# Two-layer diffusion transformer with attention, convolution and feed-forward branches

A Trainium2 kernel in Tile, and a series of changes to it. Each change is traced through the code, then its result is given.

The kernel keeps the residual in eight tiles `R` and runs two layers, each a feed-forward part, a middle part of attention plus convolution, and a second feed-forward part. The weights in `ws` stream from HBM through `rawp`, are split into high and low float32r parts in `whp` and `wlp`, and nearly every product with them is three matmuls into one of eight PSUM banks. Nearly all activations share 62 buffers of one tag in `slots`, some of them reused as rings by `cycle`. In the middle part a loop over head pairs issues scores, softmax, transposes and value products, while the generator `fill` feeds in queries, gates and merges and `cv` feeds in convolution taps. Tile orders reads and writes of a tile as the code traces them and gives slots of a tag in the order of first writes.

## The inputs

The reference program's inputs, by name, type and shape:

~~~text
x: float32 [1, 256, 1024]
c: float32 [1, 1024]
ctx: float32 [1, 256, 1024]
c_ctx: float32 [1024]
w_ada: float32 [2, 1024, 9216]
b_ada: float32 [2, 9216]
norm_g: float32 [2, 3, 1024]
w_ffn1_gu: float32 [2, 1024, 5632]
w_ffn1_down: float32 [2, 2816, 1024]
w_ffn2_gu: float32 [2, 1024, 5632]
w_ffn2_down: float32 [2, 2816, 1024]
w_in: float32 [2, 1024, 5376]
b_gate: float32 [2, 3072]
na_rpb: float32 [2, 6, 15, 31]
sw_sink: float32 [2, 6]
conv_dw_w: float32 [2, 31, 256]
conv_dw_b: float32 [2, 256]
conv_ln_g: float32 [2, 256]
conv_ln_b: float32 [2, 256]
w_out_a: float32 [2, 384, 1024]
w_out_b: float32 [2, 384, 1024]
w_out_c: float32 [2, 256, 1024]
w_out: float32 [2, 1024, 1024]
final_g: float32 [1024]
~~~

## The kernel

This version passes the check below. Parts that the changes do not touch are left out, as marked.

~~~python
from collections import deque
from contextlib import ExitStack
from itertools import cycle
import numpy as np
import concourse.bass as bass
import concourse.tile as tile
from concourse import mybir
from concourse._compat import with_exitstack
F32 = mybir.dt.float32
F32R = mybir.dt.float32r
AF = mybir.ActivationFunctionType
ALU = mybir.AluOpType
AX = mybir.AxisListType
P = 128
D = 1024
KD = 8
NX = 256
NT = 512
DEPTH = 2
DFF = 2816
KF = 22
GRID_W = 64
WIN_W = 16
HD = 64
CONV_W = 31
CPAD = CONV_W // 2
EPS = 1e-6
NEG = -1e30
NMOD = 9
MT = NMOD * KD
QSCALE = HD ** -0.5
QA, KA, VA, QB, KB, VB, U, GT = 0, 384, 768, 1152, 1536, 1664, 1792, 2304
QB_ORDER = (0, 3, 1, 4, 2, 5)
V_C = 0
V_BADA = V_C + 2 * KD
V_NG = V_BADA + DEPTH * MT
V_FG = V_NG + DEPTH * 3 * KD
V_BG = V_FG + KD
V_CW = V_BG + DEPTH * 24
V_CB = V_CW + DEPTH * 2 * CONV_W
V_LG = V_CB + DEPTH * 2
V_LB = V_LG + DEPTH * 2
V_SK = V_LB + DEPTH * 2
V_N = V_SK + DEPTH * 6
C_COS = 0
C_SIN = C_COS + NX
C_MSW = C_SIN + NX
C_N = C_MSW + 3 * NX
SEG = NX + 2 * CPAD
PH_N = C_N + 2 * 2 * SEG
NQ = NX + 2
WB, WS = 8, 4
W_AHEAD = 3
N_AFTER = 300
N_EARLY = 2
N_WT = DEPTH * (2 * (2 * KF * KD + KD * KF) + 42 * KD + KD * (3 + 3 + 2) + KD * KD)
ADA_W = (KF - 2) * 2 * KD + 6 * KF
ADA_END = (48, 88, 128)
N_ADA = DEPTH * MT - 16
N_SLOTS = 62
LOOKAHEAD = 1
N_TAP = 3
N_TB = 2
N_RAWP = 4
N_WLP = 7
N_WHP = 8
N_YF = 1
N_ROT = 2
N_PF = 4
N_PT = 8
N_POOL = 2
CV_V = (1, 1)
CV_PACE = (2, 2)
EARLY = (7, 16)
N_FIRST = {0: 3, 1: 7, 2: 5}
@with_exitstack
def dit_block_kernel(ctx, tc, xT, vec, ident_d, const, crow, gfin, rpb, ws, ada0, adaT, out):
    nc = tc.nc
    cpool = ctx.enter_context(tc.tile_pool(name="cpool", bufs=1))
    rawp = ctx.enter_context(tc.tile_pool(name="rawp", bufs=N_RAWP))
    whp = ctx.enter_context(tc.tile_pool(name="whp", bufs=N_WHP))
    wlp = ctx.enter_context(tc.tile_pool(name="wlp", bufs=N_WLP))
    slots = ctx.enter_context(tc.tile_pool(name="slots", bufs=N_SLOTS))
    small = ctx.enter_context(tc.tile_pool(name="small", bufs=8))
    psum = ctx.enter_context(tc.tile_pool(name="psum", bufs=8, space=bass.MemoryType.PSUM))
    plan = []
    uid = [0]
    def nm(s):
        uid[0] += 1
        return f"{s}_{uid[0]}"
    def S(dt=F32, name="s"):
        return slots.tile([P, 2 * NQ], dt, tag="s", name=nm(name))
    def S2(name):
        return S(F32R, name + "h"), S(F32R, name + "l")
    def ring(n, dt, name):
        return cycle([S(dt, name) for _ in range(n)])
    def PS(name="ps"):
        return psum.tile([P, NT], F32, tag="ps", name=nm(name))
    def f32(ap):
        return ap.bitcast(F32)
    def split(hi, lo, src):
        nc.scalar.activation(out=hi, in_=src, func=AF.Copy)
        nc.vector.tensor_tensor(out=lo, in0=src, in1=f32(hi), op=ALU.subtract)
    hx, hc = slice(0, NX), slice(NX, NT)
    half = (hx, hc)
    vt = cpool.tile([P, V_N], F32, name="vt")
    nc.scalar.dma_start(vt, vec)
    R = [cpool.tile([P, NT], F32, name=f"R{k}") for k in range(KD)]
    for k in range(KD):
        nc.sync.dma_start(R[k], xT[:, k, :])
    ident = cpool.tile([P, P], F32, name="ident")
    nc.scalar.dma_start(ident, ident_d)
    ones = cpool.tile([P, P], F32, name="ones")
    nc.vector.memset(ones, 1.0)
    onesC = cpool.tile([P, P], F32, name="onesC")
    nc.vector.memset(onesC, 1.0 / 256)
    oneD = cpool.tile([P, 1], F32, name="oneD")
    nc.vector.memset(oneD, 1.0 / D)
    eps = cpool.tile([P, 1], F32, name="eps")
    nc.vector.memset(eps, EPS)
    pick = cpool.tile([4, 2], F32, name="pick")
    nc.vector.tensor_tensor(out=pick, in0=ident[:4, 0:2], in1=ident[:4, 2:4], op=ALU.add)
    spare = cpool.tile([P, 1], F32, name="spare")
    junk = cpool.tile([P, NT], F32, name="junk")
    cs = S(name="cs")[:, :KD * 32].rearrange("p (k s) -> p k s", s=32)
    nc.gpsimd.memset(cs, 0.0)
    nc.scalar.activation(
        out=cs[:, :, 0:2], in_=vt[:, V_C:V_C + 2 * KD].rearrange("p (k s) -> p k s", s=2), func=AF.Silu
    )
    def phase():
        return cpool.tile([P, PH_N], F32, tag="phase", name=nm("phase"))
    mod, modA, modG = [], [], []
    for l in range(DEPTH):
        mod.append(cpool.tile([P, MT, 2], F32, name=f"mod{l}"))
        modA.append(cpool.tile([P, 3, KD, 2], F32, name=f"modA{l}"))
        modG.append(cpool.tile([P, 3, KD, 2], F32, name=f"modG{l}"))
    def shift(l, br, k, s):
        return mod[l][:, 3 * br * KD + k, s:s + 1]
    def mod_chunk(l, ch, ks=slice(0, KD)):
        br, what = divmod(ch, 3)
        n = ks.stop - ks.start
        src = mod[l][:, ch * KD + ks.start:ch * KD + ks.stop, :]
        if what == 1:
            tmp = small.tile([P, KD, 2], F32, tag="modt", name=nm("modt"), bufs=2)
            nc.vector.tensor_scalar(out=tmp[:, :n], in0=src, scalar1=1.0, scalar2=None, op0=ALU.add)
            o = V_NG + (l * 3 + br) * KD
            nc.vector.tensor_tensor(
                out=modA[l][:, br, ks], in0=tmp[:, :n],
                in1=vt[:, o + ks.start:o + ks.stop].unsqueeze(2).to_broadcast([P, n, 2]), op=ALU.mult,
            )
        elif what == 2:
            nc.vector.tensor_scalar(
                out=modG[l][:, br], in0=src, scalar1=0.5, scalar2=None, op0=ALU.mult
            )
    def ada_load(ch, h):
        raws = [S(name="araw") for _ in range(KD)]
        for k in range(KD):
            nc.sync.dma_start(raws[k][:, :NT], ada0[ch, h, k])
        return raws
    def ada_first(ch, raws):
        for h in range(2):
            pa = PS("ada")
            for k in range(KD):
                raw = raws[h][k]
                for j in range(4):
                    nc.tensor.matmul(
                        pa[32 * j:32 * j + 32, :P], cs[:, k, :], raw[:, j * P:(j + 1) * P],
                        start=(k == 0), stop=(k == KD - 1),
# ... lines 169 to 172 left out
            nc.vector.tensor_copy(sa[:, :P], pa[:, :P])
            pt = PS("adat")
            nc.tensor.transpose(pt[:, :P], sa[:, :P], ident)
            ks = slice(4 * h, 4 * h + 4)
            o = V_BADA + ch * KD
# ... lines 178 to 184 left out
    class Ada:
        def __init__(self):
            self.n = 0
            self.rows = None
        def enter(self, late):
            self.rows = phase()[:, :2 * D].rearrange("p (s k) -> p s k", s=2)
            nc.vector.tensor_copy(self.rows[:, 0, 0:1], late)
            nc.gpsimd.dma_start(self.rows, crow.unsqueeze(0).to_broadcast([P, 2, D]))
            nc.scalar.activation(out=self.rows, in_=self.rows, func=AF.Silu)
        def run(self, n):
            for _ in range(n):
                l, t = divmod(self.n + 16, MT)
                if t % KD == 0:
                    self.acc = small.tile([P, KD, 2, 2], F32, tag="macc", name=nm("macc"), bufs=2)
                raw = rawp.tile([P, D], F32, tag="raw", name=nm("araw"))
                nc.sync.dma_start(raw, adaT[self.n])
                for s in range(2):
                    for h in range(2):
                        c = slice(h * NT, (h + 1) * NT)
                        nc.vector.tensor_tensor_reduce(
                            out=junk, in0=raw[:, c], in1=self.rows[:, s, c], scale=1.0, scalar=0.0,
                            op0=ALU.mult, op1=ALU.add, accum_out=self.acc[:, t % KD, s, h:h + 1],
                        )
                self.n += 1
                if t % KD == KD - 1:
                    c = slice(t + 1 - KD, t + 1)
                    m = mod[l][:, c, :]
                    nc.vector.tensor_tensor(out=m, in0=self.acc[..., 0], in1=self.acc[..., 1], op=ALU.add)
                    o = V_BADA + l * MT
                    nc.vector.tensor_tensor(
                        out=m, in0=m, in1=vt[:, o + c.start:o + c.stop].unsqueeze(2).to_broadcast([P, KD, 2]),
                        op=ALU.add,
                    )
                    mod_chunk(l, t // KD)
    ada = Ada()
    class Stream:
        def __init__(self):
            self.pos = 0
            self.made = 0
            self.ahead = 0
            self.blks = deque()
            self.raws = deque()
            self.loaded = 0
        def load(self):
            raw = rawp.tile([P, WB * P], F32, tag="raw", name=nm("raw"))
            nc.sync.dma_start(raw, ws[self.loaded])
            self.raws.append(raw)
            self.loaded += 1
        def make(self):
            o = self.made % WB * P
            if o == 0:
                if not self.raws:
                    self.load()
                self.raw = self.raws.popleft()
            hi = whp.tile([P, WS * P], F32R, tag="wh", name=nm("wh"))
            lo = wlp.tile([P, WS * P], F32R, tag="wl", name=nm("wl"))
            split(hi, lo, self.raw[:, o:o + WS * P])
            self.made += WS
            self.blks.append((hi, lo))
        def one(self, name, l, r, c):
            i = self.pos
            self.pos += 1
            plan.append((name, l, r, c))
            if i % WS == 0:
                if i:
                    self.blks.popleft()
                while self.made < min(i + (1 + self.ahead) * WS, N_WT):
                    self.make()
            o = (i % WS) * P
            return self.blks[0][0][:, o:o + P], self.blks[0][1][:, o:o + P]
        def col(self, name, l, c, n=KD):
            return [self.one(name, l, k * P, c) for k in range(n)]
        def wide(self, name, l, r, cs):
            o = (self.pos % WS) * P
            for c in cs:
                self.one(name, l, r, c)
            n = len(cs)
            return self.blks[0][0][:, o:o + n * P], self.blks[0][1][:, o:o + n * P]
    W = Stream()
    def mm3(ps, w, x, start, stop):
        (wh, wl), (xh, xl) = w, x
        nc.tensor.matmul(ps, wh, xh, start=start, stop=False)
        nc.tensor.matmul(ps, wh, xl, start=False, stop=False)
        nc.tensor.matmul(ps, wl, xh, start=False, stop=stop)
    def steps(ps, wts, xs, sl):
        n = len(wts)
        for k in range(n):
            mm3(ps[:, sl], wts[k], (xs[k][0][:, sl], xs[k][1][:, sl]), k == 0, k == n - 1)
            yield
    def gemm(*a):
        for _ in steps(*a):
            pass
    def inv_root(groups, nt, unit):
        pt = PS("sums")
        for t in range(nt):
            for i, g in enumerate(groups):
                nc.tensor.matmul(
                    pt[:, t:t + 1], g[:, t * P:(t + 1) * P], unit, start=i == 0, stop=i == len(groups) - 1
                )
        sd = small.tile([P, 4], F32, tag="sd", name=nm("sd"), bufs=2)
        nc.scalar.activation(out=sd[:, :nt], in_=pt[:, :nt], func=AF.Sqrt, bias=eps)
        nc.vector.reciprocal(out=sd[:, :nt], in_=sd[:, :nt])
        return sd
    def inv_rms(groups, nq, unit, out, new=S):
        nt = nq // P
        sd = inv_root(groups, nt, unit)
        dg = new(name="diag")
        for t in range(nt):
            nc.vector.tensor_scalar(
                out=dg[:, t * P:(t + 1) * P], in0=ident, scalar1=sd[:, t:t + 1], scalar2=None, op0=ALU.mult
            )
        yield
        pb = PS("rstd")
        nc.tensor.matmul(pb[:, :nq], ones, dg[:, :nq], start=True, stop=True)
        rs = new(name="rs")
        nc.scalar.activation(out=rs[:, :nq], in_=pb[:, :nq], func=AF.Copy)
        out.append(rs)
    class Norm:
        def __init__(self, l, br, sets):
            self.l, self.br, self.sets = l, br, sets
            self.nq = NX * len(sets)
            self.n_first = N_FIRST[len(sets)]
            self.Q = [None] * KD
            self.sq = None
            self.rs = None
            self.H = None
        def square(self, k, eng=None):
            full = slice(0, self.nq)
            sq = S(name="sq")
            nc.scalar.activation(out=sq[:, full], in_=R[k][:, full], func=AF.Square)
            if k == 0:
                self.sq = sq
                return
            if eng is None:
                eng = nc.vector if k == KD - 1 else nc.gpsimd
            a = self.sq
            eng.tensor_tensor(out=a[:, full], in0=a[:, full], in1=sq[:, full], op=ALU.add)
        def scale(self, k):
            l, br, n = self.l, self.br, len(self.sets)
            qh, ql = S2("q")
            for s in self.sets:
                A = modA[l][:, br, k, s:s + 1]
                q = slice(NQ * s, NQ * s + NX)
                nc.scalar.activation(out=qh[:, q], in_=R[k][:, half[s]], func=AF.Identity, scale=A)
                nc.vector.scalar_tensor_tensor(
                    out=ql[:, q], in0=R[k][:, half[s]], scalar=A, in1=f32(qh[:, q]),
# ... lines 331 to 337 left out
        def tile(self, k):
            self.square(k)
            self.scale(k)
# ... lines 341 to 366 left out
        def on_q(self, ps, w, k, s):
            q = slice(NQ * s, NQ * (s + 1))
            mm3(ps[:, :NQ], w[k], (self.Q[k][0][:, q], self.Q[k][1][:, q]), k == 0, k == KD - 1)
        def parts(self, p):
            out = []
            t = S(name="fs")
            for s in self.sets:
                b = small.tile([P, 1], F32, tag="fb", name=nm("fb"), bufs=16)
                nc.vector.tensor_copy(b, p[s][:, NX:NX + 1])
                sl = half[s]
                nc.vector.tensor_tensor(out=t[:, sl], in0=p[s][:, :NX], in1=self.rs[:, sl], op=ALU.mult)
                out.append((t[:, sl], sl, b))
            return out
# ... lines 380 to 407 left out
    def traced():
        return len(nc.cur_bb.bb.instructions)
    def in_order(begin, end, n):
        prev = {}
        for j, i in enumerate(list(nc.cur_bb.bb.instructions)[begin:end + n], begin):
            if i.engine in prev:
                tc.add_manual_dep(i, prev[i.engine], mybir.DependencyInfo(
                    mybir.DependencyClass.NoSync, mybir.DependencyReason.DATA), reason="in_order")
            if j < end:
                prev[i.engine] = i.name
    class FirstNorm(Norm):
        def scale(self, k):
            qh, ql = S2("q")
            for s in self.sets:
                A, sl = modA[0][:, 0, k, s:s + 1], half[s]
                nc.scalar.activation(out=qh[:, sl], in_=R[k][:, sl], func=AF.Identity, scale=A)
                nc.vector.scalar_tensor_tensor(
                    out=ql[:, sl], in0=R[k][:, sl], scalar=A, in1=f32(qh[:, sl]),
                    op0=ALU.mult, op1=ALU.subtract,
                )
            self.Q[k] = (qh, ql)
        def first(self, fns, n):
            self.begin = traced()
            return self.blocks(fns)
        def done(self):
            in_order(self.begin, self.end, N_AFTER)
        def blocks(self, fns):
            wts, pss, gens, res = [], [], [], []
            def block():
                wts.append(fns[len(wts)]())
                pss.append(PS("f"))
                gens.append(steps(pss[-1], wts[-1], self.Q, slice(0, NT)))
            def go(gen, n=1):
                for _ in range(n):
                    next(gen, None)
# ... lines 443 to 486 left out
            bb = cpool.tile([P, KD, 4], F32R, name="bb")
# ... lines 488 to 505 left out
            sb = small.tile([P, 2 * n], F32, tag="sb", name=nm("sb"), bufs=1)
# ... lines 507 to 513 left out
    def residual(l, br, f, ps, sets):
        for s in sets:
            nc.vector.scalar_tensor_tensor(
                out=R[f][:, half[s]], in0=ps[:, half[s]], scalar=modG[l][:, br, f, s:s + 1], in1=R[f][:, half[s]],
                op0=ALU.mult, op1=ALU.add,
            )
    def project(l, br, name, xs, sets, nxt, bg=lambda f: 0):
        for f in range(KD):
            ps = PS("pr")
            gemm(ps, W.col(name, l, f * P, len(xs)), xs, slice(0, NX * len(sets)))
            residual(l, br, f, ps, sets)
            nxt(f)
            if f == KD - 2:
                nc.scalar.activation(out=spare, in_=R[f][:, 0:1], func=AF.Sqrt, bias=eps, scale=0.0)
            ada.run(bg(f))
    def ffn(l, br, norm, nxt, ada_end=None):
# ... lines 530 to 539 left out
        def bg(i):
            if not ada_end or i < 2:
                return 0
            at = min(i - 1, KF - 2) * 2 * KD + max(i + 1 - KF, 0) * KF
            return n0 + (ada_end - n0) * min(at, ADA_W) // ADA_W - ada.n
        G = []
# ... lines 546 to 578 left out
    def middle(l, norm, nxt):
# ... lines 580 to 584 left out
        nu = 2 if last else 3
        def pair(name):
            if not last:
                return S2(name)
            t = S(F32R, name)
            return t[:, hx], t[:, hc]
# ... lines 591 to 597 left out
        def w_in(c):
            return W.col("w_in", l, c)
# ... lines 600 to 620 left out
        H = norm.H
        def block(c, sl):
            ps = PS("b")
            for _ in steps(ps, w_in(c), H, sl):
                yield
            return ps
        def now(gen):
            while True:
                try:
                    next(gen)
                except StopIteration as e:
                    return e.value
        pg = now(block(U + 256 + P, qs))
        sg = S(name="sg")
        nc.scalar.activation(out=sg[:, qs], in_=pg[:, qs], func=AF.Tanh, scale=0.5)
        pu = now(block(U + P, qs))
        nc.vector.scalar_tensor_tensor(
            out=hp[:, 1, :nst, CPAD:CPAD + NX],
            in0=sg[:, qs].rearrange("p (s t) -> p s t", t=NX), scalar=1.0,
            in1=pu[:, qs].rearrange("p (s t) -> p s t", t=NX), op0=ALU.add, op1=ALU.mult,
        )
        due = []
        def after(n, fn):
            due.append([n * (2 if last else 1), fn])
        def tick(n=1):
            for d in due:
                d[0] -= n
            while due and due[0][0] <= 0:
                due.pop(0)[1]()
        def flush():
            while due:
                due.pop(0)[1]()
        yc = []
        def conv():
            accs = [S(name="cacc") for _ in range(2)]
            cw = small.tile([P, 2 * CONV_W], F32, tag="cw", name=nm("cw"), bufs=1)
            o = V_CW + l * 2 * CONV_W
            nc.vector.tensor_scalar(
                out=cw, in0=vt[:, o:o + 2 * CONV_W], scalar1=0.5, scalar2=None, op0=ALU.mult)
            def wide(t):
                return t[:, qs].rearrange("p (s t) -> p s t", t=NX)
            for j in range(CONV_W):
                for c in range(2):
                    acc, o = accs[c], c * CONV_W + j
                    x, w = hp[:, c, :nst, j:j + NX], cw[:, o:o + 1]
                    if j == 0:
                        ob = V_CB + l * 2 + c
                        nc.vector.tensor_scalar(
                            out=wide(acc), in0=x, scalar1=w, scalar2=vt[:, ob:ob + 1], op0=ALU.mult, op1=ALU.add)
                    else:
                        nc.vector.scalar_tensor_tensor(
                            out=wide(acc), in0=x, scalar=w, in1=wide(acc), op0=ALU.mult, op1=ALU.add)
                    yield
            taps = ring(N_TAP, F32, "ctap")
            sq, res = [], []
            gen = []
            def new(name):
                return next(taps)
            def mean():
                pm = PS("cmean")
                for c in range(2):
                    nc.tensor.matmul(pm[:, qs], onesC, accs[c][:, qs], start=c == 0, stop=c == 1)
                for c in range(2):
                    nc.vector.tensor_tensor(out=accs[c][:, qs], in0=accs[c][:, qs], in1=pm[:, qs], op=ALU.subtract)
                    q = new("csq")
                    nc.scalar.activation(out=q[:, qs], in_=accs[c][:, qs], func=AF.Square)
                    sq.append(q)
                after(8, sums)
            def sums():
                gen.append(inv_rms(sq, qs.stop, onesC[:, 0:1], res, new))
                next(gen[0])
                after(8, rest)
            def rest():
                next(gen[0], None)
                for c in range(2):
                    t = accs[c]
                    og, ob = V_LG + l * 2 + c, V_LB + l * 2 + c
                    nc.vector.scalar_tensor_tensor(
                        out=t[:, qs], in0=t[:, qs], scalar=vt[:, og:og + 1], in1=res[0][:, qs],
                        op0=ALU.mult, op1=ALU.mult,
                    )
                    nc.gpsimd.tensor_scalar(
                        out=t[:, qs], in0=t[:, qs], scalar1=1.0, scalar2=vt[:, ob:ob + 1], op0=ALU.mult, op1=ALU.add)
                    g = new("cg")
                    nc.scalar.activation(out=g[:, qs], in_=t[:, qs], func=AF.Tanh, scale=0.5)
                    nc.vector.scalar_tensor_tensor(
                        out=t[:, qs], in0=g[:, qs], scalar=1.0, in1=t[:, qs], op0=ALU.add, op1=ALU.mult)
                    h, lo = pair("yc")
                    nc.scalar.activation(out=h[:, qs], in_=t[:, qs], func=AF.Copy, scale=0.5)
                    nc.vector.scalar_tensor_tensor(
                        out=lo[:, qs], in0=t[:, qs], scalar=0.5, in1=f32(h[:, qs]), op0=ALU.mult, op1=ALU.subtract)
                    yc.append((h, lo))
            after(10, mean)
        cv = conv()
        def run(gen, n):
            for _ in range(n):
                if next(gen, "end") == "end":
                    return
        pvs = [PS("v") for _ in range(4)]
        for k in range(KD):
            w = W.wide("w_in", l, k * P, (VA, VA + P, VA + 2 * P, VB))
            for t in range(4):
                c = slice(t * P, (t + 1) * P)
                mm3(pvs[t], (H[k][0][:, c], H[k][1][:, c]), w, k == 0, k == KD - 1)
            run(cv, CV_V[l])
        V = [[S(F32R, "v") for _ in range(2)] for _ in range(4)]
        for t in range(4):
            for i in range(2):
                d = V[t][i][:, :NT].rearrange("p (a h d) -> p h a d", a=4, h=2)
                split(d[:, 0], d[:, 1], pvs[t][:, i * NX:(i + 1) * NX].rearrange("p (a d) -> p a d", a=4))
        qa, qb, kb = [], [], []
        def query(j):
            ps = yield from block(QA + j * P, qs)
            qh, ql = pair("q")
            nc.scalar.activation(out=qh[:, qs], in_=ps[:, qs], func=AF.Copy, scale=-QSCALE)
            nc.vector.scalar_tensor_tensor(
                out=ql[:, qs], in0=ps[:, qs], scalar=-QSCALE, in1=f32(qh[:, qs]),
                op0=ALU.mult, op1=ALU.subtract)
            qa.append((qh, ql))
        def rope(ps, scale, sl):
            z, t = next(rots), next(rots)
            nc.scalar.activation(out=z[:, sl], in_=ps[:, sl], func=AF.Copy, scale=scale)
            for i in range(4):
                r, o = slice(i * 32, (i + 1) * 32), slice((i ^ 1) * 32, ((i ^ 1) + 1) * 32)
                nc.vector.scalar_tensor_tensor(
                    out=t[r, hx], in0=ps[o, hx], scalar=scale, in1=sinT[r], op0=ALU.mult, op1=ALU.mult)
            nc.gpsimd.tensor_tensor(out=z[:, hx], in0=z[:, hx], in1=cosT, op=ALU.mult)
            nc.gpsimd.tensor_tensor(out=z[:, hx], in0=z[:, hx], in1=t[:, hx], op=ALU.add)
            return z
        def key_b():
            ps = yield from block(KB, full)
            z = rope(ps, 1.0, full)
            kh, kl = S2("kb")
            split(kh[:, full], kl[:, full], z[:, full])
            kb.append((kh, kl))
        def query_b(j):
            ps = PS("qb")
            yield from steps(ps, [W.one("w_in_qb", l, k * P, j) for k in range(KD)], H, qs)
            z = rope(ps, -QSCALE, qs)
            qh, ql = pair("qx")
            split(qh[:, qs], ql[:, qs], z[:, qs])
            qb.append((qh, ql))
        M = [None] * KD
        gates = {}
        def gate(b, f):
            pg = yield from block(GT + b * D + f * P, qs)
            if last and f % 2:
                g = gates[b, f - 1, 0][:, hc]
            else:
                gates[b, f, 0] = S(name="gate")
                g = gates[b, f, 0][:, qs]
            o = b * KD + f
            nc.scalar.activation(out=g, in_=pg[:, qs], func=AF.Tanh, bias=hb[:, o:o + 1], scale=0.5)
            gates[b, f] = g
        def merge(b, f):
            if (b, f) not in gates:
                yield from gate(b, f)
            g = gates.pop((b, f))
            ys = (ya, yb, yc)[b]
            if b == 2 and not ys:
                run(cv, 1 << 20)
                flush()
            if b == 1:
                wts = [W.one("w_out_b_perm", l, j, f * P) for j in range(3)]
            else:
                wts = W.col("w_out_a" if b == 0 else "w_out_c", l, f * P, len(ys))
            ps = PS("mo")
            yield from steps(ps, wts, ys, qs)
            nc.vector.scalar_tensor_tensor(
                out=g, in0=g, scalar=1.0, in1=ps[:, qs], op0=ALU.add, op1=ALU.mult)
            if M[f] is None:
                M[f] = g
            elif b != 1:
                nc.gpsimd.tensor_tensor(out=M[f], in0=M[f], in1=g, op=ALU.add)
            else:
                nc.vector.tensor_tensor(out=g, in0=M[f], in1=g, op=ALU.add)
                h, lo = pair("m")
                split(h[:, qs], lo[:, qs], g)
                M[f] = (h, lo)
        ya, yb = [], []
        pfs, pts = ring(N_PF, F32, "pf"), ring(N_PT, F32R, "pt")
        tbs, yfs, rots = ring(N_TB, F32, "tb"), ring(N_YF, F32, "yf"), ring(N_ROT, F32, "rot")
        hb = small.tile([P, 24], F32, tag="hb", name=nm("hb"), bufs=2)
        o = V_BG + l * 24
        nc.vector.tensor_scalar(out=hb, in0=vt[:, o:o + 24], scalar1=0.5, scalar2=None, op0=ALU.mult)
        nsink = small.tile([P, 6], F32, tag="nsink", name=nm("nsink"), bufs=2)
        o = V_SK + l * 6
        nc.vector.tensor_scalar(out=nsink, in0=vt[:, o:o + 6], scalar1=-1.0, scalar2=None, op0=ALU.mult)
        class Pair:
            def __init__(self, kind, j):
                self.kind, self.j = kind, j
                self.tb = None
                self.pf = {}
                self.p = [{} for _ in range(2)]
            def bias(self):
                if self.kind or self.tb is not None:
                    return
                self.tb = []
                for s in range(2):
                    t = next(tbs)
                    v = t[:, :6 * GRID_W]
                    nc.scalar.dma_start(v, rpb[l, 2 * self.j + s])
                    nc.scalar.activation(out=v, in_=v, func=AF.Copy, scale=-1.0)
                    self.tb.append(t)
            def qk(self, u):
                qh, ql = (qb if self.kind else qa)[self.j]
                kh, kl = kb[0] if self.kind else ka[self.j]
                pss = [PS("sc") for _ in range(2)]
                if u < 2:
                    jobs = [(slice(0, NT), slice(u * P, (u + 1) * P), full)]
                else:
                    jobs = [(half[i], slice(NX + i * P, NX + (i + 1) * P), hc) for i in range(2)]
                for o, c, k in jobs:
                    for i, (a, b) in enumerate(((qh, kh), (qh, kl), (ql, kh))):
                        for s, r in enumerate(rows):
                            nc.tensor.matmul(pss[s][:, o], a[r, c], b[r, k], start=i == 0, stop=i == 2)
                return pss
            def soft(self, u, pss):
                self.pf[u] = [self.soft_one(u, s, ps) for s, ps in enumerate(pss)]
            def soft_one(self, u, s, ps):
                pf = next(pfs)
                st = small.tile([P, 8], F32, tag="st", name=nm("st"))
# ... lines 843 to 863 left out
                for i in range(n):
                    nc.scalar.activation(
                        out=pf[:, i * w:(i + 1) * w], in_=ps[:, i * w:(i + 1) * w], func=AF.Exp,
                        bias=st[:, i:i + 1], scale=-1.0, accum_out=st[:, 2 + i:3 + i],
                    )
                if self.kind == 1:
                    o = V_SK + l * 6 + h
                    nc.scalar.activation(out=st[:, 4:4 + n], in_=st[:, 0:n], func=AF.Exp, bias=vt[:, o:o + 1])
                    nc.vector.tensor_tensor(
                        out=st[:, 2:2 + n], in0=st[:, 2:2 + n], in1=st[:, 4:4 + n], op=ALU.add)
                nc.vector.reciprocal(out=st[:, 6:6 + n], in_=st[:, 2:2 + n])
                for i in range(n):
                    c = slice(i * w, (i + 1) * w)
                    nc.scalar.activation(out=pf[:, c], in_=pf[:, c], func=AF.Copy, scale=st[:, 6 + i:7 + i])
                return pf
            def turn(self, u):
                if u == 0:
                    return
                for s in range(2):
                    if u == 1:
                        jobs = [("loc", [(u, 0, i) for i in range(2) for u in range(2)]),
                                ("ctx", [(u, NX, i) for i in range(2) for u in range(2)])]
                    else:
                        jobs = [("cc", [(2, q * NX, i) for i in range(2) for q in range(2)])]
                    for name, parts in jobs:
                        pt = PS("pt")
                        for n, (v, o, i) in enumerate(parts):
                            nc.tensor.transpose(
                                pt[:, n * P:(n + 1) * P], self.pf[v][s][:, o + i * P:o + (i + 1) * P], ident)
                        h, lo = next(pts), next(pts)
                        split(h[:, :NT], lo[:, :NT], pt)
                        self.p[s][name] = (h, lo)
            def pv(self, u):
                j = 3 if self.kind else self.j
                if u == 1:
                    self.po = [PS("pv") for _ in range(2)]
                sl, jobs = (hx, [("loc", 0), ("ctx", 2)]) if u == 1 else (hc, [("cc", 2)])
                for s in range(2):
                    n, m = len(jobs) * 4, 0
                    for name, t0 in jobs:
                        for i in range(2):
                            c = (j % 2 * 2 + s) * P
                            k = slice(i * NX, (i + 1) * NX)
                            for p in self.p[s][name]:
                                nc.tensor.matmul(
                                    self.po[s][:, sl], V[t0 + i][j // 2][:, c:c + P], p[:, k],
                                    start=m == 0, stop=m == n - 1)
                                m += 1
                if u == nu - 1:
                    h, lo = pair("y")
                    y = next(yfs)
                    for r, po in zip(rows, self.po):
                        nc.scalar.activation(out=y[r, qs], in_=po[HD:, qs], func=AF.Copy)
                        nc.vector.tensor_tensor(out=y[r, qs], in0=po[:HD, qs], in1=y[r, qs], op=ALU.add)
                    split(h[:, qs], lo[:, qs], y[:, qs])
                    (yb if self.kind else ya).append((h, lo))
                    npv[0] += 1
        npv = [0]
        def chain(*gens):
            for g in gens:
                yield from g
        early = [(b, f) for b in (2, 0, 1) for f in range(KD)][:EARLY[l]]
        fill = chain(
            query(2), *(gate(b, f) for b, f in early),
            key_b(), query_b(0), query_b(1), query_b(2),
            *(merge(2, f) for f in range(KD)), *(merge(0, f) for f in range(KD)),
        )
        n_early = 5 * KD + len(early) * KD
        before_a = n_early + sum(2 + KD * ((2, f) not in early) for f in range(KD))
        nfill = before_a + sum(3 + KD * ((0, f) not in early) for f in range(KD))
        done = 0
        def step(n):
            nonlocal done
            for _ in range(n):
                done += 1
                if next(fill, "end") == "end":
                    flush()
                    return
                if done % CV_PACE[l] == 0:
                    run(cv, 1)
                tick()
        us = [(h, u) for h in (Pair(kind, j) for kind in range(2) for j in range(3)) for u in range(nu)]
        us[0][0].bias()
        for n, _ in enumerate(chain(query(0), query(1))):
            if n % CV_PACE[l] == 0:
                run(cv, 1)
        LA = LOOKAHEAD
        N = len(us)
        W.ahead = W_AHEAD
        for n in range(N + LA):
            pss = None
            if n < N:
                h, u = us[n]
                while len((qa, qb)[h.kind]) <= h.j or (h.kind and not kb):
                    step(1)
                pss = h.qk(u)
                tick()
            if 0 <= n - LA < N:
                us[n - LA][0].turn(us[n - LA][1])
                tick()
            if pss:
                h.soft(u, pss)
                if u == 1 and us[n][0] is not us[-1][0]:
                    us[n + nu - 1][0].bias()
            want = nfill * (n + 1) // (N + LA)
            if npv[0] < 3:
                want = min(want, before_a)
            step(max(want - done, 0))
            if 0 <= n - LA < N and us[n - LA][1]:
                us[n - LA][0].pv(us[n - LA][1])
                tick()
        W.ahead = 0
        step(1 << 20)
        for f in range(KD):
            now(merge(1, f))
        project(l, 1, "w_out", M, sets, nxt)
    put_off = []
    def held(fn, k):
        if put_off:
            f, j = put_off.pop()
            f(j)
        if fn:
            put_off.append((fn, k))
    both = [0, 1]
    norm = FirstNorm(0, 0, both)
    norm.n_first = N_FIRST[0]
    for l in range(DEPTH):
        last = l == DEPTH - 1
        nxt = Norm(l, 1, both)
        ffn(l, 0, norm, nxt.tile, ADA_END[2 * l])
        norm, nxt = nxt, Norm(l, 2, [0] if last else both)
        middle(l, norm, nxt.tile)
        norm = nxt
        if not last:
            nxt = Norm(l + 1, 0, both)
            ffn(l, 2, norm, nxt.tile, ADA_END[1])
            norm = nxt
        else:
            nxt = Norm(l, 3, [0])
            rows = phase()
            gf = rows[:, :D]
            nc.gpsimd.dma_start(gf, gfin.to_broadcast([P, D]))
            fin = [[S(name="fin") for _ in range(2)] for _ in range(2)]
            def final(k):
                nxt.square(k)
                pt = PS("fin")
                for t in range(2):
                    nc.tensor.transpose(pt[:, t * P:(t + 1) * P], R[k][:, t * P:(t + 1) * P], ident)
                for t in range(2):
                    h, c = divmod(k * P, NT)
                    nc.vector.tensor_tensor(
                        out=fin[t][h][:, c:c + P], in0=pt[:, t * P:(t + 1) * P],
                        in1=gf[:, k * P:(k + 1) * P], op=ALU.mult)
# ... lines 1017 to 1029 left out
def feature_tiles(v):
    v = np.asarray(v)
    return np.ascontiguousarray(v.reshape(-1, P).T)
# ... lines 1033 to 1092 left out
SHAPES = {
# ... lines 1094 to 1096 left out
def program(nc):
    args = [nc.dram_tensor(f"in_{n}_dram", s, F32, kind="ExternalInput").ap() for n, s in SHAPES.items()]
    out = nc.dram_tensor("out_0_dram", (NX, D), F32, kind="ExternalOutput").ap()
    with tile.TileContext(nc) as tc:
        return dit_block_kernel(tc, *args, out)
def kernel(**inputs):
    import concourse.bacc as bacc
    from concourse.bass_utils import run_bass_kernel_spmd
    nc = bacc.Bacc("TRN2", target_bir_lowering=False, num_devices=1)
    plan = program(nc)
    arrays = {f"in_{k}_dram": v for k, v in pack(inputs, plan).items()}
    r = run_bass_kernel_spmd(nc, [arrays], core_ids=[0])
    return r.results[0]["out_0_dram"].reshape(1, NX, D)
~~~

## The check

Each version is built for the chip and then run in the instruction-level simulator with its race detector on. The run must end, and the outputs must be finite and agree with the reference within bounds. A version can fail by a data race (a PSUM bank conflict among them), a semaphore race, a deadlock, NaN or inf, wrong values, a read of memory that it has not written, or a refusal by the build. The simulator fills memory that was never written with NaN and refuses most reads of bytes that still belong to an earlier tile. Tile gives a tile its slot at its first write; tiles of one tag take their slots in the order in which the code first writes them, while other ready work may be reordered; a deadlock over slots is found when the kernel is built.

## Change 1, to the kernel above

~~~diff
--- before.py
+++ after.py
@@ -723,11 +723,18 @@
                 c = slice(t * P, (t + 1) * P)
                 mm3(pvs[t], (H[k][0][:, c], H[k][1][:, c]), w, k == 0, k == KD - 1)
             run(cv, CV_V[l])
-        V = [[S(F32R, "v") for _ in range(2)] for _ in range(4)]
+        VA_N = 3 * P
+        V = [S2("v") for _ in range(4)]
+        VS = [S(F32R, "vs") for _ in range(2)]
+        def value(t, j, s, part):
+            if j < 3:
+                return V[t][part][:, j * P + s * HD:j * P + (s + 1) * HD]
+            o = (t % 2 * 2 + part) * P + s * HD
+            return VS[t // 2][:, o:o + HD]
         for t in range(4):
-            for i in range(2):
-                d = V[t][i][:, :NT].rearrange("p (a h d) -> p h a d", a=4, h=2)
-                split(d[:, 0], d[:, 1], pvs[t][:, i * NX:(i + 1) * NX].rearrange("p (a d) -> p a d", a=4))
+            split(*(v[:, :VA_N] for v in V[t]), pvs[t][:, :VA_N])
+            o = t % 2 * 2 * P
+            split(VS[t // 2][:, o:o + P], VS[t // 2][:, o + P:o + 2 * P], pvs[t][:, VA_N:])
         qa, qb, kb = [], [], []
         def query(j):
             ps = yield from block(QA + j * P, qs)
@@ -956,6 +963,8 @@
                 h, u = us[n]
                 while len((qa, qb)[h.kind]) <= h.j or (h.kind and not kb):
                     step(1)
+                if u == nu - 1 and n + 1 < N:
+                    us[n + 1][0].bias()
                 pss = h.qk(u)
                 tick()
             if 0 <= n - LA < N:
@@ -963,8 +972,6 @@
                 tick()
             if pss:
                 h.soft(u, pss)
-                if u == 1 and us[n][0] is not us[-1][0]:
-                    us[n + nu - 1][0].bias()
             want = nfill * (n + 1) // (N + LA)
             if npv[0] < 3:
                 want = min(want, before_a)
~~~

The change stores values in separate high and low tiles `V` and in shared tiles `VS`, with a `value` accessor, and moves the next pair's `bias()` ahead of `qk`. Two things are to be checked: whether the columns `pv` reads from `V[t0 + i][j // 2]` are written and laid out as it assumes, and whether `tbs` still holds a pair's own bias when `soft` runs at `u == nu - 1`.

`split(*(v[:, :VA_N] for v in V[t]), pvs[t][:, :VA_N])` writes columns 0 to 383 of the high tile `V[t][0]` and the low tile `V[t][1]`, with `VA_N = 3 * P`. The fourth block goes to `VS`, and no line calls `value`. `pv` still reads `V[t0 + i][j // 2][:, c:c + P]` with `c = (j % 2 * 2 + s) * P`. For j = 0 that is columns 0 to 255, which are written but hold high parts of four heads where `pv` wants two heads' high and low parts: wrong sums, seen only when outputs are compared.

For j = 1 and s = 1, c is 384. The first `loc` matmul then reads columns 384 to 511 of `V[0][0]`, which nothing has written. Its slot is one of the 62 of tag `s` that earlier tiles used, so those bytes still belong to one of them, and the simulator refuses the read in layer 0.

As to `tbs`, layer 0 has `nu` = 3, so the refill follows `soft(1)`. In layer 1 `nu` is 2, and `bias()` refills both ring tiles before the pair's own `soft(1)`. That can alter only values, and only after the refused read.

Verdict: it reads memory that it has not written, or goes out of bounds.

Result: the version read memory that it had not written, or went out of bounds.

~~~text
RuntimeError: Attempt to read data for sbuf tensor vh_764_4116 (id: 711) accessed memory that's potentially conflicting with
  - gh_456_2375 (line 92, id: 431)
~~~

## Change 2, to the kernel above

~~~diff
--- before.py
+++ after.py
@@ -71,7 +71,6 @@
 N_POOL = 2
 CV_V = (1, 1)
 CV_PACE = (2, 2)
-EARLY = (7, 16)
 N_FIRST = {0: 3, 1: 7, 2: 5}
 @with_exitstack
 def dit_block_kernel(ctx, tc, xT, vec, ident_d, const, crow, gfin, rpb, ws, ada0, adaT, out):
@@ -685,11 +684,11 @@
                     q = new("csq")
                     nc.scalar.activation(out=q[:, qs], in_=accs[c][:, qs], func=AF.Square)
                     sq.append(q)
-                after(8, sums)
+                after(14, sums)
             def sums():
                 gen.append(inv_rms(sq, qs.stop, onesC[:, 0:1], res, new))
                 next(gen[0])
-                after(8, rest)
+                after(14, rest)
             def rest():
                 next(gen[0], None)
                 for c in range(2):
@@ -922,15 +921,18 @@
         def chain(*gens):
             for g in gens:
                 yield from g
-        early = [(b, f) for b in (2, 0, 1) for f in range(KD)][:EARLY[l]]
-        fill = chain(
-            query(2), *(gate(b, f) for b, f in early),
-            key_b(), query_b(0), query_b(1), query_b(2),
-            *(merge(2, f) for f in range(KD)), *(merge(0, f) for f in range(KD)),
-        )
-        n_early = 5 * KD + len(early) * KD
-        before_a = n_early + sum(2 + KD * ((2, f) not in early) for f in range(KD))
-        nfill = before_a + sum(3 + KD * ((0, f) not in early) for f in range(KD))
+        ahead = {b: [(b, f) for f in range(KD)] for b in range(3)}
+        def some(b, n):
+            out, ahead[b][:n] = ahead[b][:n], []
+            return [gate(*bf) for bf in out]
+        if last:
+            parts = [query(2), *some(0, 6), key_b(), query_b(0), *some(0, 2), *some(2, 2), query_b(1),
+                     *some(2, 3), query_b(2), *some(2, 3)]
+        else:
+            parts = [query(2), *some(0, 7), key_b(), query_b(0), query_b(1), query_b(2), *some(0, 1), *some(2, 1)]
+        before_a = KD * len(parts)
+        nfill = before_a + sum((3 if b == 0 else 2) + KD * ((b, f) in ahead[b]) for b in (0, 2) for f in range(KD))
+        fill = chain(*parts, *(merge(b, f) for b in (0, 2) for f in range(KD)))
         done = 0
         def step(n):
             nonlocal done
~~~

The change lengthens two conv delays and replaces `EARLY` with per-layer `parts`, interleaving gates with the queries and running `merge(0, f)` before `merge(2, f)`. Two things are to be checked: whether the gate tiles created in `parts` fit the 62 `slots` buffers with everything live beside them, and whether `before_a` keeps `merge(0, f)` behind the three `pv` results appended to `ya`.

Layer 0's `parts` makes nine gate tiles. At n = 9, before the third `ya` pair, 61 tiles are live: `H` 16, `V` 8, `accs` 2, `ctap` 2, `pf` 4, `pt` 8, `yf` 1, `kb` 2, `qb` 6, `ya` 4, gates 8. The pair's low tile is the 63rd and waits. `qb[0]` is last read by `qk(2)` at n = 11, which needs only `qb[0]`, `kb[0]` and PSUM; the delays of 14 put `rest`, whose `pb` needs the waiting `dg`, behind that `qk`. At most four banks wait before it, so `qb[0]` frees two slots. `merge(0, 7)` then frees the six of `ya`. In layer 1 `g = gates[b, f - 1, 0][:, hc]` fits sixteen gates into eight tiles and `pair` halves the queries, so the count stays under 62.

Every part yields eight times, so `before_a` is 8 * 14 = 112, or 8 * 21 = 168 in layer 1, and `merge(0, 0)` starts one step later. The `while` loop stops inside `parts`, since gates follow `query_b(2)`. `npv[0]` reaches 3 after the third append, so `len(ys)` is 3.

Verdict: it passes the check.

Result: the version passed the check.

## Change 3, to the kernel above

~~~diff
--- before.py
+++ after.py
@@ -64,14 +64,13 @@
 N_RAWP = 4
 N_WLP = 7
 N_WHP = 8
-N_YF = 1
-N_ROT = 2
-N_PF = 4
+N_ROT = 4
+N_PF = 6
 N_PT = 8
 N_POOL = 2
 CV_V = (1, 1)
 CV_PACE = (2, 2)
-EARLY = (7, 16)
+EARLY = (8, 16)
 N_FIRST = {0: 3, 1: 7, 2: 5}
 @with_exitstack
 def dit_block_kernel(ctx, tc, xT, vec, ident_d, const, crow, gfin, rpb, ws, ada0, adaT, out):
@@ -657,6 +656,7 @@
             o = V_CW + l * 2 * CONV_W
             nc.vector.tensor_scalar(
                 out=cw, in0=vt[:, o:o + 2 * CONV_W], scalar1=0.5, scalar2=None, op0=ALU.mult)
+            taps = ring(N_TAP, F32, "ctap")
             def wide(t):
                 return t[:, qs].rearrange("p (s t) -> p s t", t=NX)
             for j in range(CONV_W):
@@ -671,7 +671,6 @@
                         nc.vector.scalar_tensor_tensor(
                             out=wide(acc), in0=x, scalar=w, in1=wide(acc), op0=ALU.mult, op1=ALU.add)
                     yield
-            taps = ring(N_TAP, F32, "ctap")
             sq, res = [], []
             gen = []
             def new(name):
@@ -791,15 +790,15 @@
             if M[f] is None:
                 M[f] = g
             elif b != 1:
-                nc.gpsimd.tensor_tensor(out=M[f], in0=M[f], in1=g, op=ALU.add)
+                nc.gpsimd.tensor_tensor(out=M[f][:, qs], in0=M[f][:, qs], in1=g[:, qs], op=ALU.add)
             else:
-                nc.vector.tensor_tensor(out=g, in0=M[f], in1=g, op=ALU.add)
+                nc.vector.tensor_tensor(out=g[:, qs], in0=M[f][:, qs], in1=g[:, qs], op=ALU.add)
                 h, lo = pair("m")
-                split(h[:, qs], lo[:, qs], g)
+                split(h[:, qs], lo[:, qs], g[:, qs])
                 M[f] = (h, lo)
         ya, yb = [], []
         pfs, pts = ring(N_PF, F32, "pf"), ring(N_PT, F32R, "pt")
-        tbs, yfs, rots = ring(N_TB, F32, "tb"), ring(N_YF, F32, "yf"), ring(N_ROT, F32, "rot")
+        tbs, rots = ring(N_TB, F32, "tb"), ring(N_ROT, F32, "rot")
         hb = small.tile([P, 24], F32, tag="hb", name=nm("hb"), bufs=2)
         o = V_BG + l * 24
         nc.vector.tensor_scalar(out=hb, in0=vt[:, o:o + 24], scalar1=0.5, scalar2=None, op0=ALU.mult)
@@ -893,39 +892,37 @@
                         h, lo = next(pts), next(pts)
                         split(h[:, :NT], lo[:, :NT], pt)
                         self.p[s][name] = (h, lo)
-            def pv(self, u):
+            def pv(self):
+                po = PS("pv")
                 j = 3 if self.kind else self.j
-                if u == 1:
-                    self.po = [PS("pv") for _ in range(2)]
-                sl, jobs = (hx, [("loc", 0), ("ctx", 2)]) if u == 1 else (hc, [("cc", 2)])
-                for s in range(2):
-                    n, m = len(jobs) * 4, 0
+                def mul(sl, jobs):
+                    n = len(jobs) * 6
+                    m = 0
                     for name, t0 in jobs:
                         for i in range(2):
-                            c = (j % 2 * 2 + s) * P
                             k = slice(i * NX, (i + 1) * NX)
-                            for p in self.p[s][name]:
-                                nc.tensor.matmul(
-                                    self.po[s][:, sl], V[t0 + i][j // 2][:, c:c + P], p[:, k],
-                                    start=m == 0, stop=m == n - 1)
+                            for a, b in ((0, 0), (0, 1), (1, 0)):
+                                for s in range(2):
+                                    c = j * P + s * HD
+                                    nc.tensor.matmul(
+                                        po[rows[s], sl], V[t0 + i][a][:, c:c + HD], self.p[s][name][b][:, k],
+                                        start=m == 0, stop=m == n - 1)
                                 m += 1
-                if u == nu - 1:
-                    h, lo = pair("y")
-                    y = next(yfs)
-                    for r, po in zip(rows, self.po):
-                        nc.scalar.activation(out=y[r, qs], in_=po[HD:, qs], func=AF.Copy)
-                        nc.vector.tensor_tensor(out=y[r, qs], in0=po[:HD, qs], in1=y[r, qs], op=ALU.add)
-                    split(h[:, qs], lo[:, qs], y[:, qs])
-                    (yb if self.kind else ya).append((h, lo))
-                    npv[0] += 1
+                mul(hx, [("loc", 0), ("ctx", 2)])
+                if not last:
+                    mul(hc, [("cc", 2)])
+                h, lo = pair("y")
+                split(h[:, qs], lo[:, qs], po[:, qs])
+                (yb if self.kind else ya).append((h, lo))
+                npv[0] += 1
         npv = [0]
         def chain(*gens):
             for g in gens:
                 yield from g
         early = [(b, f) for b in (2, 0, 1) for f in range(KD)][:EARLY[l]]
         fill = chain(
-            query(2), *(gate(b, f) for b, f in early),
-            key_b(), query_b(0), query_b(1), query_b(2),
+            query(2), key_b(), query_b(0), query_b(1), query_b(2),
+            *(gate(b, f) for b, f in early),
             *(merge(2, f) for f in range(KD)), *(merge(0, f) for f in range(KD)),
         )
         n_early = 5 * KD + len(early) * KD
@@ -949,29 +946,29 @@
                 run(cv, 1)
         LA = LOOKAHEAD
         N = len(us)
+        def u_last(n):
+            return us[n][1] == nu - 1
         W.ahead = W_AHEAD
         for n in range(N + LA):
-            pss = None
             if n < N:
                 h, u = us[n]
                 while len((qa, qb)[h.kind]) <= h.j or (h.kind and not kb):
                     step(1)
-                pss = h.qk(u)
+                if u == nu - 1 and n + 1 < N:
+                    us[n + 1][0].bias()
+                h.soft(u, h.qk(u))
                 tick()
-            if 0 <= n - LA < N:
-                us[n - LA][0].turn(us[n - LA][1])
-                tick()
-            if pss:
-                h.soft(u, pss)
-                if u == 1 and us[n][0] is not us[-1][0]:
-                    us[n + nu - 1][0].bias()
             want = nfill * (n + 1) // (N + LA)
             if npv[0] < 3:
                 want = min(want, before_a)
+            if 0 <= n - LA < N:
+                h, u = us[n - LA]
+                h.turn(u)
+                tick()
             step(max(want - done, 0))
-            if 0 <= n - LA < N and us[n - LA][1]:
-                us[n - LA][0].pv(us[n - LA][1])
-                tick()
+            if 0 <= n - LA < N and u_last(n - LA):
+                h.pv()
+                tick(2)
         W.ahead = 0
         step(1 << 20)
         for f in range(KD):
~~~

The change runs `pv` once per pair into one `po`, with three high/low products per block, and reorders attention steps, fill work and ring sizes. Two things are to be checked: whether `V[t0 + i][a][:, c:c + HD]` selects the head and high/low part that `pv` intends, and whether the `N_PT` tiles of `pts` keep `loc` and `ctx` until the single `pv` reads them.

`V[t][i]` is written as `"p (a h d) -> p h a d"`, 64 high then 64 low columns per head, so `V[t0 + i][a]` selects a group of four heads, not a part. In layer 0 `turn(1)` takes all eight `pts`, and `turn(2)` takes four again before `pv`, over s = 0's `loc` and `ctx`. Both faults spoil values, but the build comes first.

The build must place the tiles of tag `s`. At fill step 105 of layer 0 (n = 9), gate (2, 7) is written and these are live: `H` 16, `V` 8, `accs` 2, `ctap` 2, gates 8, `kb` 2, `qb` 6, `pf` 6, `pt` 8, `ya` 4. That is 62. `merge(2, 0)` finds `yc` empty and calls `flush()`; `sums` asks for `dg`, the 63rd.

`accs` and `ctap` go free only after `rest`, which needs `dg`. Gates wait for merges that read `yc`; `H` waits for gates whose tiles queue behind `dg`. `qb`, `kb`, `pf`, `pt`, `V` and `ya` wait for later `qk`, `turn`, `pv` and merges, whose PSUM tiles come behind `pb`, and `pb` is first written from `dg`. Nothing frees a slot.

Verdict: it deadlocks.

Result: the version deadlocked.

~~~text
DeadlockException: Deadlock detected!
Tile phase_1386_7574 (needed by I-7575, InstTensorCopy from kernel.py::190) is waiting for a slot of tag 'phase' of pool 'cpool' (bufs=1); all of that tag's slots are held by phase_637_3439.
Tile raw_1059_5743 (needed by I-5744, InstDMACopy from kernel.py::229) is waiting for a slot of tag 'raw' of pool 'rawp' (bufs=4); all of that tag's slots are held by raw_1009_5447, raw_1025_5536, raw_1039_5621, raw_1045_5657.
Tile wl_1024_5533 (needed by I-5535, InstTensorTensor from kernel.py::102) is waiting for a slot of tag 'wl' of pool 'wlp' (bufs=7); all of that tag's slots are held by wl_1006_5428, wl_1011_5450, wl_966_5176, wl_970_5209, wl_973_5215, wl_990_5323, wl_995_5345.
[cut]
~~~
